# A change to a kernel

A Trainium2 kernel in raw Bass. Each change is traced through the code before it is run; then its result is given, and at the end why.

## The inputs

From the reference program:

~~~python
D_MODEL = 1024
BATCH = 1
SEQ = 256
DEPTH = 1
D_MIX = D_MODEL
D_CONV = D_MIX // 2
D_RET = D_MIX - D_CONV
N_RET_HEADS = 4
RET_HEAD_DIM = D_RET // N_RET_HEADS
CONV_WIDTH = 31
CHUNK = 128
D_FF = ((8 * D_MODEL // 3 + 255) // 256) * 256
D_PLE = 256
ROPE_BASE = 10000.0
EPS = 1e-6
D_IN = 2 * D_CONV + 4 * D_RET
DEPTH_2 = 2
GRID_W = 64
CTX_LEN = 256
N_MIXERS = 2
HEAD_DIM = 64
DA_HEADS = D_MODEL // (2 * HEAD_DIM)
NA_HEADS = D_MODEL // HEAD_DIM
NA_WIN_ROWS = 8
NA_WIN_COLS = 16
D_FF_2 = ((8 * D_MODEL + 3 * 256 - 1) // (3 * 256)) * 256
ROPE_THETA = 10000.0
Q_BLOCK = 128
_drawn_inputs = setup_inputs
def setup_inputs(seed=0):
    out = dict(first_inputs(seed))
    for name, value in second_inputs(seed + 1).items():
        if name != "x":
            out[name + "_2"] = value
    return out
def setup_inputs(seed=0):
    import zlib
    import numpy as np
    out = dict(_drawn_inputs(seed))
    spreads = {}
    factors = {'mix_pre_norm': 4.377,
     'conv_dw_b': 4.599,
     'conv_ln_w': 8.0,
     'conv_ln_b': 8.0,
     'mix_post_norm': 7.416,
     'ffn_pre_norm': 7.502,
     'ffn_post_norm': 8.0,
     'ple_post_norm': 8.0,
     'ada_b_2': 4.408,
     'norm_mix_2': 8.0,
     'norm_ffn_2': 5.067,
     'da_lambda_q1_2': 7.526,
     'da_lambda_k1_2': 8.0,
     'da_subln_2': 8.0,
     'na_rpb_2': 200.0,
     'norm_final_2': 23.274}
    for name, (base, spread) in spreads.items():
        noise = np.random.default_rng([zlib.crc32(name.encode()), seed]).standard_normal(out[name].shape)
        drawn = base * np.exp(spread * noise) if base else spread * noise
        out[name] = __import__('jax').numpy.asarray(drawn.astype(out[name].dtype))
    for name, factor in factors.items():
        out[name] = (out[name] * factor).astype(out[name].dtype)
    return out
~~~

## The kernel

This version passes the check below. Parts that the changes do not touch are left out, as marked.

~~~python
from contextlib import ExitStack
import numpy as np
import concourse.bass as bass
from concourse import mybir
F32 = mybir.dt.float32
F32R = mybir.dt.float32r
BF16 = mybir.dt.bfloat16
ALU = mybir.AluOpType
ACT = mybir.ActivationFunctionType
AX_X = mybir.AxisListType.X
P = 128
D = 1024
KT = D // P
SEQ = 256
NT = 2 * SEQ
# ... lines 16 to 18 left out
HALF = 4
SLOTS = 4
# ... lines 21 to 37 left out
def plan():
    out, step, pair = {}, 0, 0
    for name, steps in PHASES:
        out[name] = ph = Phase(name, step, steps, pair)
        step += steps
        pair += ph.pairs
# ... lines 44 to 49 left out
RET_BANKS = (0, 1, 3, 0)
Q0, QP0 = 2 * PH["q0"].step0, PH["q0"].pair0
V1 = 2 * PH["v1"].step0
CHUNKS, CHUNK = 4, 6
WOVEN = CHUNK * (CHUNKS - 1)
ATT0 = 3 * DA_H
def chunk_unit(n):
    j, m, half = n // CHUNK, n % CHUNK // 2, n % 2
    return Q0 + 8 * m + 2 * j + half
def set_of(w):
    return 1 if w >= WOVEN and w % 2 else 0
CTX_TILES = (range(0, 3), range(3, 6), range(6, KT))
XL_COUNT = {"m0": 6 * KT, "f0": 8 * KT, "m1": 10 * KT, "f1": 11 * KT}
SPREAD = ["pre1", "post1", "fpre1", "fpost1", "ple1", "m0", "f0", "m1", "f1", "final"]
SUMMED = {"post1": "out", "fpost1": "dn", "ple1": "pg", "f0": "wo0", "m1": "dn0", "f1": "wo1", "final": "dn1"}
NORMS = ["pre1", "c0", "post1", "fpre1", "fpost1", "ple1", "m0", "f0", "m1", "f1", "final"]
PCOLS = [("mix_pre", KT), ("mix_post", KT), ("ffn_pre", KT), ("ffn_post", KT), ("ple_post", KT), ("final", KT),
         ("n_mix", 2 * KT), ("n_ffn", 2 * KT), ("ada_b", 96), ("conv_w", CONV_T * CONV_W), ("conv_b", CONV_T),
         ("ln_w", CONV_T), ("ln_b", CONV_T), ("subln", 1), ("lam", 256)]
PAT = {}
_at = 0
for _n, _w in PCOLS:
    PAT[_n] = (_at, _w)
    _at += _w
NPAR = _at
ADA_UNITS = 6 * D // P
# ... lines 76 to 81 stand in the diff
    ADA_WOVEN[_n] = (_per, _slots, _at, _per * PH[_n].pairs)
    _at += _per * PH[_n].pairs
ADA_EARLY = ADA_WOVEN["gu0"][2]
assert _at == 2 * ADA_UNITS and ADA_EARLY == 5 * KT
def ada_row(a):
    return a + (0 if a < 2 * KT or a >= 5 * KT else KT if a < 4 * KT else -2 * KT)
def section(l, part):
    return KT * ([0, 1, 4, 2, 3, 5][part] if l == 0 else part)
def last_tenant(name, s):
    last = None
    for other, (_, slots, a0, units) in ADA_WOVEN.items():
        if other == name:
            return last
        if s < slots:
            last = max(a for a in range(a0, a0 + units) if (a - a0) % slots == s)
def slot_tenants(name, s):
    n = 0
    for other, (_, slots, _, units) in ADA_WOVEN.items():
        if other == name:
            return n
        n += units // slots if s < slots else 0
def build(nc, wall, wada, cond, xin, pin, par, tab, tab_ret, tab_rope, tab_mask, rpb, out):
    with ExitStack() as ctx:
        sems = {}
        def S(name):
            if name not in sems:
                sems[name] = ctx.enter_context(nc.semaphore(name))
            return sems[name]
        base = nc.sbuf_base
        base = (base + 31) // 32 * 32
        limit = nc.sbuf_usable_end
        arena_bytes = (limit - base) // 32 * 32
        ctx.enter_context(nc.sbuf_tensor("arena", [P, arena_bytes // 4], F32))
        cursor = [base]
        def at(name, shape, offset, dt=F32):
            size = 4 * int(np.prod(shape[1:]))
            assert offset + size <= base + arena_bytes, (name, offset + size - base - arena_bytes)
            return nc.alloc_sbuf_tensor_at(name, shape, dt, offset=offset)
        def sb(name, shape, dt=F32):
            o = cursor[0]
            cursor[0] = (o + 4 * int(np.prod(shape[1:])) + 31) // 32 * 32
            return at(name, shape, o, dt)
        class Region:
            def __init__(self, offset, size):
                self.o, self.end = offset, offset + size
            def take(self, name, shape, dt=F32):
                o = self.o
                self.o = (o + 4 * int(np.prod(shape[1:])) + 31) // 32 * 32
                assert self.o <= self.end, (name, self.o - self.end)
                return at(name, shape, o, dt)
        h = sb("h", [P, KT, NT])
        xs_at = cursor[0]
        xh = sb("xh", [P, KT, NT], F32R)
        xl = sb("xl", [P, KT, NT], F32R)
        y = sb("y", [P, KT, NT])
        y_at = cursor[0] - 4 * KT * NT
        raw = sb("raw", [P, SLOTS, HALF, 256])
        wh = sb("wh", [P, SLOTS, HALF, 256], F32R)
        wl = sb("wl", [P, SLOTS, HALF, 256], F32R)
        rstd_at = cursor[0]
        rstd = sb("rstd", [P, SEQ])
        rcol = sb("rcol", [P, NT // P])
        ones = sb("ones", [P, P])
        ident = sb("ident", [P, P])
        mod = sb("mod", [P, 2, 48, 2])
        gsc = sb("gsc", [P, 2, 2, KT, 2])
        lam4 = sb("lam4", [P, 8])
        eps = sb("eps", [P, 1])
        idle = sb("idle", [P, 1])
        big_at = cursor[0]
        BIG = 4 * FT * NT * 2
        assert big_at + BIG <= base + arena_bytes, big_at + BIG - base - arena_bytes
        prm_at = (big_at + BIG + 31) // 32 * 32
        prm = at("prm", [P, NPAR], prm_at)
        sq = at("sq", [P, KT, NT], xs_at)
        yc = at("yc", [P, KT, SEQ], big_at)
# ... lines 158 to 163 stand in the diff
        u = r.take("u", [P, 16, SEQ])
        vb = r.take("vb", [P, 2, 512])
        up = r.take("up", [P, CONV_T, CONV_W - 1 + SEQ])
        cy = r.take("cy", [P, CONV_T, SEQ])
        sw = r.take("sw", [P, 8, SEQ])
        st = r.take("st", [P, RET_H, 384])
        on = r.take("on", [P, 2, RET_H, P])
        dt_ = r.take("dt_", [P, RET_H, 384])
        rcs = r.take("rcs", [P, 2, SEQ])
        ssq = r.take("ssq", [P, 8])
        csb = at("csb", [P, 2, D], big_at + BIG - 8 * D)
        ada = at("ada", [P, ADA_SLOTS, D], big_at + BIG - 8 * D - 4 * D * ADA_SLOTS)
        ada_late = at("ada_late", [P, 2, D], y_at + 8 * D)
        spare = (prm_at + 4 * PAT["lam"][0] + 31) // 32 * 32
        unread = nc.alloc_sbuf_tensor_at("unread", [P, D], BF16, offset=spare)
        assert r.o <= big_at + BIG - 8 * D - 4 * D * ADA_SLOTS and spare + 2 * D <= base + arena_bytes
        mix = at("mix", [P, KT, SEQ], y_at)
        r = Region(big_at + 8 * FT * SEQ, BIG - 8 * FT * SEQ - 4 * D * (ADA_SLOTS + 2))
        ptf = r.take("ptf", [P, 2, SEQ])
        pth = r.take("pth", [P, 2, SEQ], F32R)
        ptl = r.take("ptl", [P, 2, SEQ], F32R)
        ppo = r.take("ppo", [P, KT, SEQ])
        r = Region(big_at, BIG)
        qkp = r.take("qk", [P, KT, 2, NT])
        qk = qkp[:].rearrange("p k m t -> p m k t")
        vv = r.take("vv", [P, 4, D])
# ... lines 190 to 192 left out
        qkl = at("qkl", [P, 2, 2, NT], qkl_at, F32R)
# ... lines 194 to 200 left out
        swh = at("sww", [P, KT, 2, SEQ], y_at)
# ... lines 202 to 208 left out
        sm1 = at("sm1", [P, 4, 8], rstd_at)
        qks = r.take("qks", [P, 2, SEQ + NT], F32R)
        qksl = r.take("qksl", [P, 2, SEQ + NT], F32R)
        o1 = at("o1", [P, 2, D], y_at)
        e1 = at("e1", [P, 2, 2, 512], y_at + 8 * D)
        mask = at("mask", [P, SEQ], y_at + 12 * D)
        ps = ctx.enter_context(nc.psum_tensor("ps", [P, 8, 512], F32))
# ... lines 216 to 220 left out
        bank_free = S("bank_free")
        def sums(name):
            return rstd_ps if name == "c0" else sums_ps
        def pair_banks(j, n, wide=False):
            if n == SEQ and wide:
                return ps[:, 2 * j:2 * j + 2, 0:SEQ]
            if n == SEQ:
                return ps[:, j, :].rearrange("p (a b) -> p a b", a=2)
            return ps[:, 2 * j:2 * j + 2, :]
        def tile_bank(j, o, n, wide=False):
            return ps[:, j, o * SEQ:o * SEQ + SEQ] if n == SEQ and not wide else ps[:, 2 * j + o, 0:n]
# ... lines 232 to 244 left out
        def run(eng, ph, body, peel=0):
# ... lines 246 to 252 left out
        def pair_done(eng, ph, i, pair):
            eng.wait_ge(units_done, i * (2 * ph.body) + (2 * ph.step0 + 2 * ph.per_pair * (pair + 1) + SLOTS))
# ... lines 255 to 291 left out
        def _(sp):
            def load(u_, slot, at_=None):
                sp.wait_ge(lo_ready, u_ + 1)
                sp.dma_start(raw[:, slot, :, :], wall[u_ if at_ is None else at_, :, :, :]).then_inc(landed[slot], 16)
# ... lines 296 to 303 left out
            def swap_halves(j):
                sp.wait_ge(bank_free, QP0 + 3 * j + 2 + 2)
# ... lines 306 to 431 left out
        def _(pool):
            def low(u_, slot):
                pool.wait_ge(hi_ready, u_ + 1)
                nc.gpsimd.tensor_tensor(wl[:, slot, :, :], raw[:, slot, :, :], wh[:, slot, :, :].bitcast(F32),
# ... lines 436 to 446 left out
            def input_lows(src, xh0):
                for k in range(KT):
                    pool.wait_ge(S("xh_ready"), xh0 + k + 1)
                    nc.gpsimd.tensor_tensor(xl[:, k, 0:SEQ], src[:, k, 0:SEQ], xh[:, k, 0:SEQ].bitcast(F32), ALU.subtract)\
# ... lines 451 to 457 left out
            def rotate(head):
                hh, hd = head % 2, head
                pool.wait_ge(bank_free, QP0 + 3 * (head // 2) + 2 + 2)
# ... lines 461 to 474 left out
                nc.gpsimd.tensor_tensor(qkr[:, hh, :, 0:SEQ], qkr[:, hh, :, 0:SEQ], sww[:, :, hd, :], ALU.add)\
# ... lines 476 to 492 left out
            pool.wait_ge(bank_free, PH["v1"].pair0 + 2)
# ... lines 494 to 507 left out
        def _(act):
            def high(u_, n, slot):
                act.wait_ge(landed[slot], n * 16)
                act.wait_ge(units_done, u_ + 1)
                nc.scalar.activation(wh[:, slot, :, :], raw[:, slot, :, :], ACT.Copy).then_inc(hi_ready, 1)
# ... lines 513 to 537 left out
            def square_pair(ph, name, n, p, src=None):
# ... lines 539 to 542 left out
                if src is None:
                    pair_done(act, ph, 0, p)
                    src = pair_banks(p % 2, n)
                elif n == NT and p == 3:
                    for o in range(2):
                        if o == 0:
                            act.wait_ge(S("tile_ready"), 1 + (name == "m1"))
                        else:
                            act.wait_ge(bank_free, ph.pair0 + p + 3)
                        nc.scalar.activation(new[:, o, :], src[:, 2 * p + o, 0:n], ACT.Square).then_inc(S("sq_new"), 1)
                    return
                else:
                    act.wait_ge(bank_free, ph.pair0 + p + 3)
                    src = src[:, 2 * p:2 * p + 2, 0:n]
                nc.scalar.activation(new, src, ACT.Square).then_inc(S("sq_new"), 2)
            def stream_summed(ph, name, n, src=None):
# ... lines 559 to 561 left out
                for j in range(ph.steps):
                    if j or name != "post1":
                        high_step(ph, 0, j)
                    if name == "post1" and j == 0:
                        act.wait_ge(S("p_in"), 16)
                        nc.scalar.activation(pth[:], ptf[:], ACT.Copy).then_inc(S("p_hi"), 1)
# ... lines 568 to 583 left out
            def split(sem, count0, src, n, scale=None, between=None):
                for k in range(KT):
# ... lines 586 to 588 left out
                    nc.scalar.activation(xh[:, k, 0:n], src[:, k, 0:n], ACT.Copy,
                                         scale=1.0 if scale is None else scale[:, k:k + 1]).then_inc(S("xh_ready"), 1)
            def split_shifted(count0, l, shift, n):
                for k in range(KT):
                    act.wait_ge(S("xr_ready"), count0 + k + 1)
                    for c in range(n // SEQ):
                        t = slice(c * SEQ, c * SEQ + SEQ)
                        nc.scalar.activation(xh[:, k, t], y[:, k, t], ACT.Identity,
                                             bias=mod[:, l, section(l, shift) + k, c:c + 1]).then_inc(S("xh_ready"), 1)
            def split_part(count0, l, c, tiles, src):
                for k in tiles:
                    act.wait_ge(S("xr_ready"), count0 + k + 1)
                    nc.scalar.activation(xh[:, k, c * SEQ:c * SEQ + SEQ], src[:, k, :], ACT.Identity,
# ... lines 602 to 613 left out
            def condition_to(banks, parts=(0, 1)):
                for c in parts:
                    nc.scalar.activation(banks[c], csb[:, c, :].rearrange("p (a b) -> p a b", a=2), ACT.Copy)\
                        .then_inc(S("cond_psum"), 1)
            def take(ph, i, j, dst, src, func):
                pair_done(act, ph, i, j)
                act.wait_ge(bank_free, i * 2 + (ph.pair0 + j + 2))
                settled(act)
                nc.scalar.activation(dst, src, func).then_inc(bank_free, 1)
            for i in range(2):
# ... lines 624 to 626 left out
                take(PH["in_u"], i, 0, u[:, 2 * i:2 * i + 2, :], pair_banks(0, SEQ), ACT.Sigmoid)
                high_step(PH["in_u"], i, 1)
            def take_qkg(i):
                gate = isinstance(i, int)
                if gate:
                    act.wait_ge(bank_free, PH["in_f"].pair0 + 4 + 2)
# ... lines 633 to 635 left out
                for j in range(2):
                    high_step(PH["in_f"], i, j)
                    take(PH["in_f"], i, j, u[:, bass.ds(i * 4 + (2 * j + 4), 2), :], pair_banks(j, SEQ),
                         ACT.Silu if gate else ACT.Copy)
# ... lines 640 to 645 left out
            nc.scalar.activation(csb[:], csb[:], ACT.Silu).then_inc(S("cond_ready"), 1)
            act.wait_ge(S("ret_in"), 32)
            nc.scalar.activation(rope_ps, rcs[:], ACT.Copy).then_inc(S("ret_table"), 1)
            for j in range(2):
                high_step(PH["in_v"], 0, j)
                take(PH["in_v"], 0, j, vb[:, :, 256 * j:256 * j + 256],
                     ps[:, 2 * j:2 * j + 1, :].rearrange("p a (b c) -> p (a b) c", b=2), ACT.Copy)
# ... lines 653 to 665 left out
            preload(ACT.Silu)
# ... lines 667 to 671 left out
            for c in range(CONV_T):
                nc.scalar.activation(mix[:, c, :], cy[:, c, :], ACT.Silu, scale=par_ap("ln_w", c, 1),
                                     bias=par_ap("ln_b", c, 1)).then_inc(S("mix_conv"), 1)
                act.wait_ge(S("mix_conv"), c + 1)
                nc.scalar.activation(xh[:, c, 0:SEQ], mix[:, c, :], ACT.Copy).then_inc(S("xh_ready"), 1)
            act.wait_ge(S("mix_ret"), 1)
            for c in range(CONV_T, KT):
                nc.scalar.activation(xh[:, c, 0:SEQ], mix[:, c, :], ACT.Copy).then_inc(S("xh_ready"), 1)
            second_step(PH["out"])
            act.dma_start(ptf[:], pin).then_inc(S("p_in"), 16)
            def take_pp(pair):
                if pair < 3:
                    act.wait_ge(S("pp_ready"), pair + 1)
                else:
                    act.wait_ge(units_done, PP0 + 2 + SLOTS)
                nc.scalar.activation(ppo[:, 2 * pair:2 * pair + 2, :],
                                     ps[:, PP_BANKS[pair], :].rearrange("p (a b) -> p a b", a=2), ACT.Copy).then_inc(S("pp_taken"), 1)
            stream_summed(PH["out"], "post1", SEQ)
            take_pp(0)
            norm("fpre1", h, SEQ, 0)
            split("xr_ready", KT, y, SEQ, None, {2: take_pp, 4: take_pp})
            second_step(PH["gu"])
            take_pp(3)
            def gate_up(ph, n, f0):
                def body(i, ahead=0):
                    for j in range(2):
                        if j >= ahead:
# ... lines 699 to 705 stand in the diff
                if ph.name == "gu1":
                    second_step(ph)
                if ph.name != "gu0":
                    preload(ACT.Silu)
                body(0, 1)
                with act.Fori(1, ph.iters) as i:
                    body(i)
            gate_up(PH["gu"], SEQ, 0)
            stream_summed(PH["dn"], "fpost1", SEQ)
            second_step(PH["pg"])
            split("h_ready", KT, h, SEQ)
            ph = PH["pg"]
            preload(ACT.Sigmoid)
            for p in range(4):
                if p:
                    square_pair(ph, "ple1", SEQ, p - 1, ppo)
                pair_done(act, ph, 0, p)
                nc.scalar.activation(pair_banks(p % 2, SEQ), pair_banks(p % 2, SEQ), ACT.Sigmoid).then_inc(S("sigm_ready"), 1)
                if p < 3:
                    high_step(ph, 0, p + 1)
                if p < 3:
                    split_part(2 * KT, 0, 1, CTX_TILES[p], yc)
            square_pair(ph, "ple1", SEQ, 3, ppo)
            preload(ACT.Sqrt)
            root("ple1", SEQ)
            act.dma_start(rope[:], tab_rope).then_inc(S("rope_in"), 16)
            for l in range(2):
# ... lines 733 to 751 left out
                if l == 0:
# ... lines 753 to 764 left out
                    def probs(w):
# ... lines 766 to 769 left out
                        nc.scalar.activation(pt[:, q, :, :], ps[:, b, :].rearrange("p (a b) -> p a b", a=4), ACT.Copy)\
                            .then_inc(S("pt_ready"), 1)
                    def take_o(w):
                        head, k3, r6, b = w // 3, w % 3, w % 6, 7 - 4 * set_of(w)
                        act.wait_ge(S("pv_done"), w + 1)
                        for t in range(1 if k3 < 2 else 2):
                            settled(act)
                            ins = nc.scalar.activation(qk[:, 0, head, (k3 + t) * P:(k3 + t) * P + P], ps[:, b, t * P:t * P + P],
                                                       ACT.Copy, scale=sm[:, r6, 8 + 2 * t:9 + 2 * t])
# ... lines 779 to 783 left out
                    def out_high(b, t):
                        act.wait_ge(S("o_t"), 4 * b + t + 1)
                        nc.scalar.activation(xh[:, 4 * b:4 * b + 4, t * P:t * P + P],
                                             ps[:, 4 + t, :].rearrange("p (a b) -> p a b", a=4), ACT.Copy,
# ... lines 788 to 816 left out
                else:
                    def nprobs(v):
                        for m in range(2):
                            act.wait_ge(S("npt_psum"), v * 2 + (m + 5))
                            act.wait_ge(S("npv_done"), v + 2)
                            nc.scalar.activation(pt1[:, m, :, :], ps[:, 4 + m, :].rearrange("p (a b) -> p a b", a=4), ACT.Copy)\
                                .then_inc(S("npt_ready"), 1)
                    def out_high(b):
                        for t in range(2):
                            act.wait_ge(S("no_t"), 2 * b + t + 1)
                            nc.scalar.activation(xh[:, 4 * b:4 * b + 4, t * P:t * P + P].rearrange("p a (r c) -> p a r c", c=64),
                                                 ps[:, t + 2 * b, :].rearrange("p (a r c) -> p a r c", a=4, c=64)[:, :, :, ::-1],
                                                 ACT.Copy).then_inc(S("oh_ready"), 1)
# ... lines 830 to 838 left out
                            for m in range(2):
                                nc.scalar.activation(e1[:, q, m, :], ps[:, 2 * q + m, :], ACT.Exp, bias=sm1[:, w, 2 + m:3 + m],
                                                     accum_out=sm1[:, w, 4 + m:5 + m]).then_inc(S("ne_ready"), 1)
                    steps(act, KT // 2, 4, 2, step)
                    out_high(1)
                n = NT if l == 0 else SEQ
                stream_summed(PH[f"wo{l}"], f"f{l}", n, h)
                split_shifted((4 + 3 * l) * KT, l, 3, n)
                if l == 0:
                    for half in range(2):
                        condition_to(csb_late, (half,))
                        if half:
                            preload(ACT.Silu)
                        u_ = 2 * (PH["gu0"].step0 + 1) + half
                        high(u_, u_ // SLOTS + 1, u_ % SLOTS)
                gate_up(PH[f"gu{l}"], n, FT * (l + 1))
                stream_summed(PH[f"dn{l}"], ("m1", "final")[l], n, h)
        @block.tensor
        def _(pe):
            def unit_ready(ph, i, j, half):
                c = 2 * (ph.step0 + j) + half
                pe.wait_ge(lo_ready, i * (2 * ph.body) + (c + 1 + SLOTS))
                return c % SLOTS
            def banks_ready(ph, i, pair):
                pe.wait_ge(bank_free, i * 2 + (ph.pair0 + pair + 1))
            def three(o, wa, wb, xa, xb, start, stop):
# ... lines 865 to 870 stand in the diff
                        pair = j // ph.per_pair
                        if j % ph.per_pair == 0:
                            banks_ready(ph, i, pair)
                        for half in range(2):
                            slot = unit_ready(ph, i, j, half)
                            k0 = 2 * HALF * (j % ph.per_pair) + HALF * half
                            for o in range(2):
                                c = slice(o * P, o * P + P)
                                if within and isinstance(i, int) and (i, j) == (0, 0) and (half, o) in within:
                                    within[half, o]()
                                for kk in range(min(HALF, ktiles - k0)):
                                    k = k0 + kk
# ... lines 883 to 888 stand in the diff
                run(pe, ph, body, ph.iters - 1 if within else 0)
            def tokens(ph, tiles):
                def body(i):
                    for j in range(2):
                        banks_ready(ph, i, j)
                        for half in range(2):
                            slot = unit_ready(ph, i, j, half)
                            for t in range(tiles):
                                o = ps[:, 2 * j + t // 2, (t % 2) * 256:(t % 2) * 256 + 256]
                                for kk in range(HALF):
                                    k = HALF * half + kk
                                    xa, xb = xh[:, k, t * P:t * P + P], xl[:, k, t * P:t * P + P]
                                    s0, s1_ = k == 0 and t % 2 == 0, k == KT - 1
                                    nc.tensor.matmul(o, xa, wh[:, slot, kk, :], start=s0, stop=False, skip_group_check=True)
                                    nc.tensor.matmul(o, xb, wh[:, slot, kk, :], start=False, stop=False, skip_group_check=True)
                                    mm = nc.tensor.matmul(o, xa, wl[:, slot, kk, :], start=False, stop=s1_,
                                                          skip_group_check=True)
                            mm.then_inc(units_done, 1)
                run(pe, ph, body)
            def wide_tokens(ph, within):
                for n in range(8):
                    u_, block, quarter = V1 + n, n // 4, n % 4
                    pe.wait_ge(lo_ready, u_ + 1 + SLOTS)
                    for t in range(4):
                        if n == 0 and t % 2 == 0:
                            pe.wait_ge(bank_free, ph.pair0 + 1 + t // 2)
                        o = ps[:, 4 * block + t, :]
                        for kk in range(2):
                            k = 2 * quarter + kk
                            xa, xb = xh[:, k, t * P:t * P + P], xl[:, k, t * P:t * P + P]
                            wa, wb = wh[:, u_ % SLOTS, kk::2, :], wl[:, u_ % SLOTS, kk::2, :]
                            nc.tensor.matmul(o, xa, wa, start=k == 0, stop=False, skip_group_check=True)
                            nc.tensor.matmul(o, xb, wa, start=False, stop=False, skip_group_check=True)
                            mm = nc.tensor.matmul(o, xa, wb, start=False, stop=k == KT - 1, skip_group_check=True)
# ... lines 923 to 925 left out
            def keep_busy(count, bank):
                for _ in range(count):
                    nc.tensor.matmul(ps[:, bank, 0:SEQ], filler[:, 0:P], filler, start=True, stop=True, skip_group_check=True)
            filler = ones[:].bitcast(BF16)
            def norm_sum(name, n, t0=0, waiting=(0, 0, 0)):
# ... lines 931 to 934 left out
                def column(part, first, last):
                    for t in tokens_:
                        mm = nc.tensor.matmul(sums(name)[:, t:t + 1], part[:, t * P:t * P + P], ones[:, 0:1],
                                              start=first and t == tokens_[0], stop=last, skip_group_check=True)
                    return mm
                if name in SUMMED:
# ... lines 941 to 943 left out
                    pe.wait_ge(bank_free, PH[SUMMED[name]].pair0 + 5)
# ... lines 945 to 977 left out
            pe.wait_ge(bank_free, PH["out"].pair0 + 2)
# ... lines 979 to 1013 left out
            def project_p(pair):
                b = PP_BANKS[pair]
                for o in range(2 * pair, 2 * pair + 2):
# ... lines 1017 to 1020 left out
                if pair < 3:
# ... lines 1022 to 1026 left out
            flat = [(wh[:, s, :, :].rearrange("p a b -> p (a b)"), wl[:, s, :, :].rearrange("p a b -> p (a b)")) for s in slots]
# ... lines 1028 to 1040 left out
            for l in range(2):
# ... lines 1042 to 1047 left out
                if l == 0:
                    def project(n, part):
                        pair, m, half = n // 2, n % CHUNK // 2, n % 2
                        slot, b = (Q0 + n) % SLOTS, 2 * (pair % 2)
                        if part == 0:
                            if half == 0:
                                pe.wait_ge(bank_free, QP0 + pair + 1)
                            pe.wait_ge(lo_ready, Q0 + n + 1 + SLOTS)
                        if m < 2:
                            c = slice(part * P, part * P + P)
                            for kk in range(HALF):
                                k = HALF * half + kk
                                if part == 0 and pair == 0:
                                    pe.wait_ge(S("xl_ready"), XL_COUNT["m0"] - KT + k + 1)
                                mm = three(ps[:, b + part, :], wh[:, slot, kk, c], wl[:, slot, kk, c], xh[:, k, :], xl[:, k, :],
                                           k == 0, k == KT - 1)
                        else:
                            for t in range(2 * part, 2 * part + 2):
                                o = ps[:, b + part, (t % 2) * 256:(t % 2) * 256 + 256]
                                for kk in range(HALF):
                                    k = HALF * half + kk
                                    xa, xb = xh[:, k, t * P:t * P + P], xl[:, k, t * P:t * P + P]
                                    nc.tensor.matmul(o, xa, wh[:, slot, kk, :], start=k == 0 and t % 2 == 0, stop=False,
                                                     skip_group_check=True)
                                    nc.tensor.matmul(o, xb, wh[:, slot, kk, :], start=False, stop=False, skip_group_check=True)
                                    mm = nc.tensor.matmul(o, xa, wl[:, slot, kk, :], start=False, stop=k == KT - 1,
                                                          skip_group_check=True)
                        if part == 1:
                            mm.then_inc(units_done, 1)
                    def reuse(w, sem, each):
                        if w == WOVEN + 1:
                            pe.wait_ge(bank_free, PH["wo0"].pair0 + 2)
                        elif w:
                            pe.wait_ge(S(sem), each * (w if w <= WOVEN else w - 1))
                    def scores(w):
# ... lines 1083 to 1088 left out
                        for queries, keys, to in blocks:
                            for term, (q_, k_) in enumerate(((qkh, qkh), (qkh, qkl), (qkl, qkh))):
                                for m in range(2):
                                    rows = slice(64 * m, 64 * m + 64)
                                    mm = nc.tensor.matmul(ps[:, b + m, to], q_[rows, hh, 0, queries], k_[rows, hh, 1, keys],
                                                          start=term == 0, stop=term == 2, skip_group_check=True)
# ... lines 1095 to 1102 left out
                    def values(w):
                        q, head, k3, b = w % 2, w // 3, w % 3, 7 - 4 * set_of(w)
                        reuse(w, "o_taken", 1)
                        pe.wait_ge(bank_free, QP0 + 3 * (head // 2) + 3 + 2)
# ... lines 1107 to 1146 left out
                else:
# ... lines 1148 to 1154 left out
                    def nvalues(v, tile, q):
                        pe.wait_ge(S("no_taken"), v + 1)
                        for m in range(2):
                            pe.wait_ge(S("npt_ready"), v * 2 + (m + 3))
                            for c in range(4):
                                mm = nc.tensor.matmul(ps[:, 6 + q, 64 * m:64 * m + 64], pt1[:, m, c, :],
                                                      v1[:, c, bass.ds(tile * P + 64 * m, 64)],
                                                      start=m == 0 and c == 0, stop=c == 3, skip_group_check=True)
                        mm.then_inc(S("npv_done"), 1)
                    def nscores(i, w):
# ... lines 1165 to 1168 left out
                        for term, (q_, k_) in enumerate(((qks, qks), (qks, qksl), (qksl, qks))):
                            for m in range(2):
                                rows = slice(64 * m, 64 * m + 64)
                                mm = nc.tensor.matmul(ps[:, 2 * q + m, :], q_[rows, b, t * P:t * P + P], k_[rows, b, SEQ:],
                                                      start=term == 0, stop=term == 2, skip_group_check=True)
                        mm.then_inc(S("ns_ready"), 1)
                    def first_scores():
                        pe.wait_ge(bank_free, PH["v1"].pair0 + 4)
# ... lines 1177 to 1184 left out
                    def step(i, w):
# ... lines 1186 to 1192 left out
                        if first and w == 2:
                            pe.wait_ge(bank_free, PH["wo1"].pair0 + 2)
# ... lines 1195 to 1210 left out
        def _(dve):
            link = Link(dve, "dve_link")
            V = nc.vector
            for name, n in (("ada_used", ADA_SLOTS), ("bank_free", 2), ("f_lo", 2), ("osq_done", 2), ("npt_ready", 2), ("no_taken", 2)):
# ... lines 1215 to 1228 left out
            def scale_in(src, n, gain):
                def scaled(k):
                    V.tensor_tensor(y[:, k, 0:n], src[:, k, 0:n], rstd_ps[:, 0:n], ALU.mult).then_inc(S("xr_ready"), 1)
                def low(k):
                    xh_count[0] += 1
                    dve.wait_ge(S("xh_ready"), xh_count[0])
                    V.scalar_tensor_tensor(xl[:, k, 0:n], y[:, k, 0:n], gain[:, k:k + 1], xh[:, k, 0:n].bitcast(F32),
                                           ALU.mult, ALU.subtract).then_inc(S("xl_ready"), 1)
                lagged(scaled, low, 4)
            def modulate(l, w, n):
# ... lines 1239 to 1244 left out
                def low(k):
                    for c, t in enumerate(parts):
                        xh_count[0] += 1
                        dve.wait_ge(S("xh_ready"), xh_count[0])
                        V.scalar_tensor_tensor(xl[:, k, t], y[:, k, t], mod[:, l, section(l, 3 * w) + k, c:c + 1],
                                               xh[:, k, t].bitcast(F32), ALU.add, ALU.subtract).then_inc(S("xl_ready"), 1)
                lagged(scaled, low, 2)
            def modulate_part(l, c, tiles, lows, to):
                t = slice(c * SEQ, c * SEQ + SEQ)
                tiles, lows = list(tiles), list(lows)
                for n_ in range(max(len(tiles), len(lows))):
# ... lines 1256 to 1258 left out
                    for k in lows[n_:n_ + 1]:
                        if k is None:
                            continue
                        xh_count[0] += 1
                        dve.wait_ge(S("xh_ready"), xh_count[0])
                        V.scalar_tensor_tensor(xl[:, k, t], to[:, k, :], mod[:, l, section(l, 0) + k, c:c + 1],
                                               xh[:, k, t].bitcast(F32), ALU.add, ALU.subtract).then_inc(S("xl_ready"), 1)
# ... lines 1266 to 1286 left out
            def modulation(l, parts, gains):
                last_row = l * ADA_UNITS + max(section(l, part) for part in parts) + KT
                dve.wait_ge(ada_used, last_row + ADA_SLOTS)
                for part in parts:
                    rows = mod[:, l, section(l, part):section(l, part) + KT, :]
                    ins = V.tensor_tensor(rows, rows, par_ap("ada_b", l * ADA_UNITS + KT * part, KT).unsqueeze(2)
                                          .to_broadcast([P, KT, 2]), ALU.add)
                    if part == parts[-1]:
                        link(ins)
                for w, name in enumerate(("n_mix", "n_ffn")):
                    if 1 + 3 * w in parts:
                        o = section(l, 1 + 3 * w)
                        V.scalar_tensor_tensor(gsc[:, l, w, :, :], mod[:, l, o:o + KT, :], 1.0,
                                               par_ap(name, l * KT, KT).unsqueeze(2).to_broadcast([P, KT, 2]),
                                               ALU.add, ALU.mult).then_inc(S("gsc_ready"), 1)
                dve.wait_ge(S("gsc_ready"), gains)
            def low_tile(src, n, k):
                xh_count[0] += 1
                dve.wait_ge(S("xh_ready"), xh_count[0])
                V.tensor_tensor(xl[:, k, 0:n], src[:, k, 0:n], xh[:, k, 0:n].bitcast(F32), ALU.subtract)\
# ... lines 1307 to 1310 left out
            def add_normed(src, gain):
# ... lines 1312 to 1314 left out
                def add(k):
                    post[0] += 1
                    dve.wait_ge(S("post_scaled"), post[0])
                    V.tensor_tensor(h[:, k, 0:SEQ], h[:, k, 0:SEQ], src[:, k, 0:SEQ], ALU.add).then_inc(S("h_ready"), 1)
                lagged(scaled, add, 1)
            def add_squares(name, n, p):
                new, acc = square_sums(name, n)
                dve.wait_ge(S("sq_new"), 8 * list(SUMMED).index(name) + 2 * p + 2)
                if n == NT:
                    if p:
                        link(V.tensor_tensor(acc, acc, new[:, 0, :], ALU.add))
                        V.tensor_tensor(acc, acc, new[:, 1, :], ALU.add).then_inc(S("acc_ready"), 1)
                        dve.wait_ge(S("acc_ready"), 3 * list(SUMMED).index(name) + p + 1)
                    else:
                        V.tensor_tensor(acc, new[:, 0, :], new[:, 1, :], ALU.add).then_inc(S("acc_ready"), 1)
                        dve.wait_ge(S("acc_ready"), 3 * list(SUMMED).index(name) + 1)
                    return
                if p:
                    link(V.tensor_tensor(acc_ps, new[:, 0, :], acc_ps, ALU.add))
                else:
                    link(V.tensor_copy(acc_ps, new[:, 0, :]))
                if p < 2:
                    V.tensor_tensor(acc_ps, new[:, 1, :], acc_ps, ALU.add).then_inc(S("acc_ready"), 1)
                else:
                    V.tensor_tensor(acc, new[:, 1, :], acc_ps, ALU.add).then_inc(S("acc_ready"), 1)
                dve.wait_ge(S("acc_ready"), 3 * list(SUMMED).index(name) + p + 1)
            post = [0]
            def take(ph, n, dst):
                def body(i):
                    for j in range(2):
                        pair_done(dve, ph, i, j)
                        V.tensor_scalar(dst[:, bass.ds(i * 4 + 2 * j, 2), 0:n], pair_banks(j, n), 1.0, None, ALU.mult)\
                            .then_inc(bank_free, 1)
                run(dve, ph, body)
            def take_summed(ph, dst, norm):
                for p in range(4):
# ... lines 1351 to 1357 left out
                    V.tensor_scalar(dst[:, 2 * p:2 * p + 2, 0:SEQ], pair_banks(p % 2, SEQ), 1.0, None, ALU.mult)\
                        .then_inc(bank_free, 1)
            def take_tokens(ph, tiles, dst):
                def body(i):
                    for j in range(2):
                        condition(ph, i, j)
                        pair_done(dve, ph, i, j)
                        V.tensor_scalar(dst[:, :, bass.ds(i * 512 + 256 * j, 256)],
                                        ps[:, 2 * j:2 * j + tiles // 2, :].rearrange("p a (b c) -> p (a b) c", b=2),
                                        1.0, None, ALU.mult).then_inc(bank_free, 1)
                run(dve, ph, body)
            def take_wide(block, dst):
                dve.wait_ge(units_done, V1 + 4 * (block + 1) + SLOTS)
                for t in range(0, 4, 2):
                    V.tensor_scalar(dst[:, t:t + 2, 512 * block:512 * block + 512], ps[:, 4 * block + t:4 * block + t + 2, :],
                                    1.0, None, ALU.mult).then_inc(bank_free, 1)
            def take_gated(ph, n, l, w, norm):
                for p in range(4):
                    condition(ph, p // 2, p % 2)
                    if p:
                        add_squares(norm, n, p - 1)
                    pair_done(dve, ph, 0, p)
                    for o in range(2):
                        k = 2 * p + o
                        for c in range(n // SEQ):
                            t = slice(c * SEQ, c * SEQ + SEQ)
                            row = section(l, 2 + 3 * w) + k
                            ins = V.scalar_tensor_tensor(h[:, k, t], tile_bank(p % 2, o, n)[:, t], mod[:, l, row, c:c + 1],
                                                         h[:, k, t], ALU.mult, ALU.add)
                        if n == NT and p == 3 and o == 0:
                            ins.then_inc(S("tile_ready"), 1)
                    ins.then_inc(bank_free, 1)
            def gate_up(ph, n, f0):
                def body(i):
# ... lines 1392 to 1399 stand in the diff
                                        fh[n][:, f1, :].rearrange("p a b -> p (a b)").bitcast(F32),
                                        ALU.subtract).then_inc(S("f_lo"), 1)
                run(dve, ph, body)
            recip("pre1", SEQ)
            dve.wait_ge(S("prm_in"), 16)
            scale_in(h, SEQ, par_ap("mix_pre"))
            dve.wait_ge(S("xl_ready"), KT)
            for m in range(2):
                V.tensor_tensor(y[:, m, 0:64], par_ap("lam", 128 * m, 64), par_ap("lam", 128 * m + 64, 64), ALU.mult)\
                    .then_inc(S("lam_mul"), 1)
            dve.wait_ge(S("lam_mul"), 2)
            V.tensor_reduce(lam4[:, 0:2], y[:, 0:2, 0:64], AX_X, ALU.add).then_inc(S("lam_dot"), 1)
            ph = PH["in_u"]
            cw0 = PAT["conv_w"][0]
            def take_gated_half(i):
                pair_done(dve, ph, i, 1)
                dve.wait_ge(bank_free, ph.pair0 + 2 * i + 3)
                V.tensor_tensor(up[:, 2 * i:2 * i + 2, CONV_W - 1:], pair_banks(1, SEQ), u[:, 2 * i:2 * i + 2, :],
                                ALU.mult).then_inc(bank_free, 1)
            def taps(i, t0, t1):
                done = 2 * CONV_W * i
                def tap(t, t_):
                    for c in (2 * i, 2 * i + 1):
                        dve.wait_ge(S("conv_tap"), t * 2 + (2 * t_ + done + c % 2 - 1))
                        V.scalar_tensor_tensor(conv_ps[:, c, :], up[:, c, bass.ds(t + t_, SEQ)],
                                               prm[:, bass.ds(t + (t_ + cw0 + c * CONV_W), 1)],
                                               conv_ps[:, c, :], ALU.mult, ALU.add).then_inc(S("conv_tap"), 1)
# ... lines 1427 to 1431 left out
            for i in range(2):
                if i == 0:
                    take_gated_half(0)
                dve.wait_ge(bank_free, ph.pair0 + 2 * i + 4)
                for c in (2 * i, 2 * i + 1):
                    V.tensor_scalar(conv_ps[:, c, :], up[:, c, 0:SEQ], par_ap("conv_w", c * CONV_W, 1), par_ap("conv_b", c, 1),
                                    ALU.mult, ALU.add).then_inc(S("conv_tap"), 1)
# ... lines 1439 to 1445 left out
                for c in (2 * i, 2 * i + 1):
                    dve.wait_ge(S("conv_tap"), 2 * CONV_W * i + 2 * last + c % 2 - 1)
                    V.scalar_tensor_tensor(cy[:, c, :], up[:, c, last:last + SEQ], par_ap("conv_w", c * CONV_W + last, 1),
                                           conv_ps[:, c, :], ALU.mult, ALU.add).then_inc(S("conv_tap"), 1)
# ... lines 1450 to 1452 left out
            for n_, c in enumerate((0, 4, 2, 6)):
# ... lines 1454 to 1458 left out
                V.tensor_tensor(at_u, turned_ps, sw[:, tiles, :], ALU.add).then_inc(S("ret_roped"), 1)
# ... lines 1460 to 1465 left out
            for c in range(CONV_T):
                ins = V.scalar_tensor_tensor(cy[:, c, :], ps[:, 2, 0:SEQ], -1.0 / 512, cy[:, c, :], ALU.mult, ALU.add)
# ... lines 1468 to 1470 left out
            V.tensor_reduce(ssq[:], on[:].rearrange("p a b c -> p (a b) c"), AX_X, ALU.add).then_inc(S("ret_ssq"), 1)
# ... lines 1472 to 1478 left out
            link(V.tensor_scalar(lam4[:, 5:6], lam4[:, 4:5], -LAM_INIT, None, ALU.add))
# ... lines 1480 to 1506 left out
            for p in range(4):
# ... lines 1508 to 1510 left out
                V.tensor_tensor(ppo[:, 2 * p:2 * p + 2, :], ppo[:, 2 * p:2 * p + 2, :], pair_banks(p % 2, SEQ), ALU.mult)\
                    .then_inc(bank_free, 1)
# ... lines 1513 to 1516 left out
            for l in range(2):
# ... lines 1518 to 1522 left out
                if l == 0:
                    def take_pair(pair):
                        j, m, b = pair // 3, pair % 3, 2 * (pair % 2)
                        dve.wait_ge(units_done, Q0 + 2 * pair + 2 + SLOTS)
                        src = ps[:, b:b + 2, :]
                        if m < 2:
                            V.tensor_scalar(qk[:, m, 2 * j:2 * j + 2, :], src, 1.0, None, ALU.mult).then_inc(bank_free, 1)
                        else:
                            V.tensor_scalar(vv[:, :, 256 * j:256 * j + 256], src.rearrange("p a (b c) -> p (a b) c", b=2),
                                            1.0, None, ALU.mult).then_inc(bank_free, 1)
# ... lines 1533 to 1545 left out
                    def combine(w):
# ... lines 1547 to 1553 left out
                        for t in range(tiles):
                            c = slice(0, 512) if k3 < 2 else slice(t * 256, t * 256 + 256)
                            ins = V.scalar_tensor_tensor(e2[:, q, 0, c], e2[:, q, 1, c], sm[:, r6, 9 + 2 * t:10 + 2 * t],
                                                         e2[:, q, 0, c], ALU.mult, ALU.add)
# ... lines 1558 to 1577 left out
                    def out_low(b):
                        for t in range(4):
                            dve.wait_ge(S("oh_ready"), 4 * b + t + 1)
                            x_ = (slice(None), slice(4 * b, 4 * b + 4), slice(t * P, t * P + P))
                            V.scalar_tensor_tensor(xl[x_], ps[:, 4 + t, :].rearrange("p (a b) -> p a b", a=4),
                                                   par_ap("subln"), xh[x_].bitcast(F32), ALU.mult, ALU.subtract)\
                                .then_inc(S("ol_ready"), 1)
                    modulation(0, (3, 4, 2), 2)
                    for pair in range(CHUNK // 2):
                        take_pair(pair)
# ... lines 1588 to 1611 left out
                else:
                    def take_query(p):
                        pair_done(dve, PH["q1"], 0, p)
                        src = pair_banks(p % 2, SEQ, True).rearrange("p a (r c) -> p a r c", c=64)[:, :, :, ::-1]
                        to = q1[:, 2 * p:2 * p + 2, :].rearrange("p a (r c) -> p a r c", c=64)
                        V.tensor_scalar(to, src, 0.125, None, ALU.mult).then_inc(bank_free, 1)
# ... lines 1618 to 1625 left out
                    for t in range(2):
                        V.tensor_tensor(bias[:, t, :, :], bias[:, t, :, :], mask[:].unsqueeze(1).to_broadcast([P, NA_H, SEQ]),
                                        ALU.add).then_inc(S("masked"), 1)
                    def nmax(i, w):
# ... lines 1630 to 1632 left out
                        pair = ps[:, 2 * q:2 * q + 2, :]
                        link(V.tensor_tensor(pair[:, :, 0:SEQ], pair[:, :, 0:SEQ], bias[:, t, heads, :], ALU.add))
                        link(V.tensor_reduce(sm1[:, r4, 0:2], pair, AX_X, ALU.max))
# ... lines 1636 to 1643 left out
                    def out_low(b):
                        for t in range(2):
                            dve.wait_ge(S("oh_ready"), 8 + 2 * b + t + 1)
                            x_ = (slice(None), slice(4 * b, 4 * b + 4), slice(t * P, t * P + P))
                            V.tensor_tensor(xl[x_].rearrange("p a (r c) -> p a r c", c=64),
                                            ps[:, t + 2 * b, :].rearrange("p (a r c) -> p a r c", a=4, c=64)[:, :, :, ::-1],
                                            xh[x_].bitcast(F32).rearrange("p a (r c) -> p a r c", c=64),
# ... lines 1651 to 1766 left out
~~~

## The check

Each version is built for the chip and then run in the instruction-level simulator with its race detector on. The run must end, and the outputs must be finite and agree with the reference within bounds. A version can fail by a data race, a semaphore race, a deadlock, NaN or inf, wrong values, a read of memory that it has not written, or a refusal by the build. The simulator fills memory that was never written with NaN and refuses most reads of bytes that still belong to an earlier tile.

## Change 1, to the kernel above

~~~diff
--- before.py
+++ after.py
@@ -76,6 +76,7 @@
 ADA_SLOTS = 4
 ADA_WOVEN = {"out": (3, 3, 0, 6)}
 OUT_ROWS = ((0, 1, 2), (3,), (4,), (5,))
+JOINED = ('gu1',)
 IN_U = (0, 1, 4, 5, 2, 3, 6, 7)
 _at = 6
 for _n, _per, _slots in (("gu", 1, 2), ("dn", 3, 3), ("gu0", 2, 2), ("dn0", 3, 2)):
@@ -158,6 +159,8 @@
         fh = {SEQ: at("fh1", [P, FT, SEQ], big_at, F32R), NT: at("fh2", [P, FT, NT], big_at, F32R)}
         fl = {SEQ: at("fl1", [P, FT, SEQ], big_at + 4 * FT * SEQ, F32R),
               NT: at("fl2", [P, FT, NT], big_at + 4 * FT * NT, F32R)}
+        xhl = at("xhl", [P, 2, KT, NT], xs_at, F32R)
+        sf = at("sf", [P, 2, 2, NT], y_at)
         sil = at("sil", [P, 2, NT], y_at)
         ft = at("ft", [P, 2, NT], y_at + 8 * NT)
         r = Region(big_at, BIG)
@@ -699,7 +702,12 @@
                             high_step(ph, i, j)
                         pair_done(act, ph, i, j)
                         act.wait_ge(S("f_lo"), i * 2 + (f0 + j + 1))
-                        nc.scalar.activation(sil[:, j, 0:n], tile_bank(j, 0, n), ACT.Silu).then_inc(S("silu_ready"), 1)
+                        if ph.name in JOINED:
+                            nc.scalar.activation(sf[:, :, j, SEQ:NT], ps[:, 2 * j:2 * j + 2, SEQ:NT], ACT.Copy)\
+                                .then_inc(S(f"small_{ph.name}"), 1)
+                            act.wait_ge(S(f"joined_{ph.name}"), i * 2 + (j + 1))
+                        nc.scalar.activation(sil[:, j, 0:n], tile_bank(j, 0, n, ph.name in JOINED), ACT.Silu)\
+                            .then_inc(S("silu_ready"), 1)
                         act.wait_ge(bank_free, i * 2 + (ph.pair0 + j + 3))
                         settled(act)
                         nc.scalar.activation(fh[n][:, i * 2 + j, :], ft[:, j, 0:n], ACT.Copy).then_inc(S("f_hi"), 1)
@@ -865,6 +873,10 @@
                 nc.tensor.matmul(o, wa, xa, start=start, stop=False, skip_group_check=True)
                 nc.tensor.matmul(o, wa, xb, start=False, stop=False, skip_group_check=True)
                 return nc.tensor.matmul(o, wb, xa, start=False, stop=stop, skip_group_check=True)
+            def joined(o, wa, wb, k):
+                nc.tensor.matmul(o, wa, xhl[:, :, k, 0:SEQ], start=k == 0, stop=False, skip_group_check=True)
+                return nc.tensor.matmul(o[:, SEQ:2 * SEQ], wb, xh[:, k, 0:SEQ], start=False, stop=k == KT - 1,
+                                        skip_group_check=True)
             def features(ph, n, a=xh, b=xl, ktiles=KT, fresh=None, wide=False, within=None):
                 def body(i):
                     for j in range(ph.body):
@@ -883,6 +895,9 @@
                                     if fresh and o == 0 and pair == 0:
                                         sem, n0, each = fresh
                                         pe.wait_ge(S(sem), n0 + each * (k + 1))
+                                    if ph.name in JOINED:
+                                        mm = joined(ps[:, 2 * pair + o, :], wh[:, slot, kk, c], wl[:, slot, kk, c], k)
+                                        continue
                                     mm = three(tile_bank(pair, o, n, wide), wh[:, slot, kk, c], wl[:, slot, kk, c],
                                                a[:, k, 0:n], b[:, k, 0:n], k == 0 and (n == NT or wide or o == 0), k == ktiles - 1)
                             mm.then_inc(units_done, 1)
@@ -1392,8 +1407,13 @@
                     for j in range(2):
                         condition(ph, i, j)
                         dve.wait_ge(S("f_lo"), i * 2 + (f0 + j + 1))
+                        if ph.name in JOINED:
+                            dve.wait_ge(S(f"small_{ph.name}"), i * 2 + (j + 1))
+                            V.tensor_tensor(pair_banks(j, n, True), pair_banks(j, n, True), sf[:, :, j, SEQ:NT], ALU.add)\
+                                .then_inc(S(f"joined_{ph.name}"), 1)
                         dve.wait_ge(S("silu_ready"), i * 2 + (f0 + j + 1))
-                        V.tensor_tensor(ft[:, j, 0:n], sil[:, j, 0:n], tile_bank(j, 1, n), ALU.mult).then_inc(bank_free, 1)
+                        V.tensor_tensor(ft[:, j, 0:n], sil[:, j, 0:n], tile_bank(j, 1, n, ph.name in JOINED), ALU.mult)\
+                            .then_inc(bank_free, 1)
                         dve.wait_ge(S("f_hi"), i * 2 + (f0 + j + 1))
                         f1 = bass.ds(i * 2 + j, 1)
                         V.tensor_tensor(fl[n][:, f1, :].rearrange("p a b -> p (a b)"), ft[:, j, 0:n],
~~~

### Trace

1. The hunks in order:
- `JOINED = ('gu1',)` is a new constant.
- `xhl` [P,2,KT,NT] F32R at `xs_at` and `sf` [P,2,2,NT] fp32 at `y_at` are new names over old bytes.
- ScalarE `gate_up`: for gu1 it copies `ps[:, 2j:2j+2, SEQ:NT]` to `sf`, increments `small_gu1`, waits on `joined_gu1`, and takes Silu from `tile_bank(j, 0, n, True)`.
- TensorE: a new `joined`, two matmuls per k.
- `features`: gu1 calls `joined` on bank `2 * pair + o` and skips `three`.
- VectorE `gate_up`: waits on `small_gu1`, adds `sf` into `ps[:, 2j:2j+2, 0:SEQ]`, increments `joined_gu1`, and multiplies from bank 2j+1.

2. Does `xhl` really cover xh and xl? `xh` holds 4·8·512 = 16384 bytes, a multiple of 32, and `sb` starts each tensor at a rounded cursor. So `xl` starts at xs_at+16384. `xhl[:, 1, k, 0]` lies 4096 elements after `xhl[:, 0, k, 0]`, which is the same 16384 bytes. Index 0 is xh and index 1 is xl, both F32R. The step fits a 16-bit field.

3. Arithmetic. Matmul one streams [xh_k | xl_k], 512 columns, with wa: columns 0:256 gain wa·xh and columns 256:512 gain wa·xl. Matmul two adds wb·xh to 256:512. The sum of the halves is the three products of `three`. An output [P,512] with a moving operand [P,2,256] has the same form as `wide_tokens`, where `wh[:, u_ % SLOTS, kk::2, :]` feeds `ps[:, 4 * block + t, :]`. One output fills one 2 KiB bank.

4. Flags. `start=k == 0` comes once per bank per unit pair, at half 0, kk 0, and covers the full bank. Tile o=1 lies in another bank, so its start cannot clear o=0's bits. Under the Trainium skill's PSUM page, the start clears the bank's bits and sets those of the columns it writes. Matmul two without start then accumulates on 256:512. Columns 0:256 never receive a stop; the same page gives `last_mm` no observable effect, and the call has `skip_group_check=True`. No fault there.

5. Banks. gu1 was narrow: pair j in bank j. It now takes 2j and 2j+1. For unit 0, `banks_ready` asks `bank_free >= pair0 + 1`. With the preset of 2, this proves all earlier pairs but the last free. The last pair of wo1 (p=3) is narrow and sits in bank 1, which `take_gated` reads through `tile_bank(p % 2, o, n)`. Now gu1's unit 0, o=1 writes bank 1. Can it arrive before that read? Its inputs come from norm f1 over all of h, including tiles 6 and 7 written by the p=3 read. VectorE issues `modulate` after `take_gated`, and each `xl` tile follows a product with `rstd_ps`, itself a result of those squares. TensorE must have `xl_ready` before reading xl; the `fresh` branch stands before the `joined` call and is not skipped by the `continue`. The gu1 call is left out, so the exact argument is not visible, but the old path read the same xl under the same wait. The dependence orders the bank 1 read first.

6. Banks 2 and 3 are first written by unit 1. Their previous printed use in layer 1 is `ps[:, t + 2 * b, :]` with b=1, read by `out_high(1)` and `out_low(1)`. Those feed wo1's inputs, long before. The homes of `sums_ps`, `rstd_ps` and `acc_ps` are left out. f1's statistics are finished before the last xl tile, and unit 0 has consumed all eight tiles before unit 1 starts. That order holds whichever bank they use.

7. Leaving gu1: D_FF is 2816, so FT = 22 and there are 11 trips. Unit 21 has j=1, banks 2 and 3. dn1's pair 0 uses bank 0 and its wait proves unit 20 (banks 0, 1) free. dn1's pair 1 uses bank 1, also unit 20's. The last pair can remain in banks 2 and 3 without conflict.

8. Does `sf` cross `sil` or `ft`? In bytes from y_at: sil[j] is 2048j to 2048j+1024; ft[j] is 4096+2048j to +1024. `sf[:, 0, j, SEQ:NT]` is 2048j+1024 to 2048j+2048, and `sf[:, 1, j, SEQ:NT]` is 4096+2048j+1024 to +2048. They interleave without overlap. `y[:, k, 0:SEQ]` takes only the first 1024 bytes of each 2048 and is disjoint too. `e1` and `mask` start at 8192 and 12288, past sf's 8192 bytes. `o1` does overlap, but its values were transposed for wo1's inputs, before gu1's `pair_done`.

9. Semaphore run. Let u = 2i+j. ScalarE: `pair_done`, then f_lo >= f0+u+1, copy, small becomes u+1, wait joined >= u+1. VectorE: same f_lo threshold, small >= u+1, add, joined becomes u+1, then silu_ready.
- u=0: the f_lo preset of 2 covers it; small 1, joined 1.
- u=11: f_lo requires the low of unit 9, same j; small 12, joined 12.
- u=21: 22 and 22.
Each semaphore has one writer and one increment per unit, starting at zero and used only by gu1. No cycle appears: the copy needs only TensorE and f_lo of u-2, and the add needs only the copy.

10. Reuse of `sf[:, :, j]`: the copy of unit u overwrites what the add of u-2 read. That add raised `joined`, Silu followed, then the multiply, f_hi, and f_lo, which the copy awaited. Ordered by completion.

11. PSUM collisions. ScalarE's copy of banks 2j and 2j+1 ends before the add, by `small`. The add ends before Silu on bank 2j, by `joined`. The multiply on bank 2j+1 waits `silu_ready`, so it sees the completed add as well, despite both being on VectorE. TensorE works meanwhile on the other two banks, and returns after `bank_free` of u-2.

12. Legality. The add has one PSUM input and one SBUF input, [P,2,256] each, and writes fp32. The multiply has sil in SBUF and ps in PSUM. ScalarE reads PSUM and writes SBUF. All are allowed. The new tensors lie inside existing regions, so no space is added.

13. Weighing: no step ended in a fault. The riskiest new access is unit 0's write of bank 1, closed by the data dependence through `xl_ready`, with `sem, n0, each = fresh` and its wait still ahead of `joined`. The remaining doubt is in omitted lines: the gu1 call and the `settled` helper. The forecast is a run that ends with matching values.

Verdict before the run: it passes the check (chance of passing: 88 in 100).

### Result

The version read memory that it had not written, or went out of bounds.

~~~text
RuntimeError: Attempt to read data for sbuf tensor xhl_72 (id: 30) accessed memory that's potentially conflicting with
  - xh_50 (line 120, 
~~~

## Trying a fix

The message refuses a read through `xhl_72`, because the bytes are potentially conflicting with `xh_50`; the text is cut after "line 120, ". The only reads of `xhl` are in `joined`, at `xhl[:, :, k, 0:SEQ]`. Yet ScalarE writes its index 0 through `xh` and VectorE its index 1 through `xl`; nothing writes through `xhl`. The change's `at("xhl", ...)` made a third tensor over bytes owned by the other two. Step 2's addresses are right, but equal addresses do not transfer ownership. One tensor has to own all 32768 bytes, with both names as its views, so that `xl` is cured as well. Copying into `xhl` would need room and waits. `sf` is written and read under its own name and needs no such mending.

~~~diff
--- before.py
+++ after.py
@@ -133,6 +133,7 @@
         h = sb("h", [P, KT, NT])
         xs_at = cursor[0]
-        xh = sb("xh", [P, KT, NT], F32R)
-        xl = sb("xl", [P, KT, NT], F32R)
+        xhl = sb("xhl", [P, 2, KT, NT], F32R)
+        xh = xhl[:, 0, :, :]
+        xl = xhl[:, 1, :, :]
         y = sb("y", [P, KT, NT])
         y_at = cursor[0] - 4 * KT * NT
@@ -160,5 +161,4 @@
         fl = {SEQ: at("fl1", [P, FT, SEQ], big_at + 4 * FT * SEQ, F32R),
               NT: at("fl2", [P, FT, NT], big_at + 4 * FT * NT, F32R)}
-        xhl = at("xhl", [P, 2, KT, NT], xs_at, F32R)
         sf = at("sf", [P, 2, 2, NT], y_at)
         sil = at("sil", [P, 2, NT], y_at)
~~~

Writes through both views now belong to the tensor that `joined` reads. The cursor still advances 32768 bytes, so every later offset stays. `qk` already shows that a view can be sliced again. Remaining risks are a left-out use that needs a tensor rather than a view, `sq` still sharing the first half, the interleaved `sf`, and columns 0:256 that see a start but no stop. These are modest beside the cured ownership fault. Chance of passing: 80 in 100.

The patched version passed the check.

The run bears out the ownership cause and rules out, for this check, the forecast's worries about left-out uses of `xh`, `sf` and the missing stop. The patched version was not run on a chip. It only quiets the check: the same instructions use the same addresses, and no wait or part of the change is lost. "a third tensor" miscounts: `sq = at("sq", [P, KT, NT], xs_at)` already names the first half.

## Why change 1 failed

The deciding rule comes from the check's text and the message: in most reads, bytes must be read through the tensor that wrote them. Before the change, `three` read the high and low halves through the same tensors that ScalarE and VectorE had written, so each read met its own owner. `sq` lay over the first half too, but gu1 did not read through it.

A chip would likely be unharmed (not run). An operand is a start address with steps and counts, as the Trainium skill's SBUF page describes it, and these are equal in both versions. Only the checker objects.

The trace in hindsight. Step 2 went wrong. It asked "Does `xhl` really cover xh and xl?", computed the offset of 16384 bytes correctly, and took matching addresses as enough. It never asked who writes those bytes under the name `xhl` before `joined` reads them. The check's own text says that most reads of bytes that belong to an earlier tile are refused.

Step 12 looked at engines, memories and space but again not at ownership. Step 13 consequently ranked the bank 1 write as the riskiest access, though the read of `xhl` was the one that failed. The patched version leaves that bank write, the missing stop and the interleaved `sf` as they were, and passes.

Step 9 is loose at u=0. The threshold is f0+1 = 45, so the preset of 2 needs 43 earlier `f_lo` increments beside it. The 44 from the earlier phases supply them, and the conclusion stands.

To carry over. When a change adds a tensor over bytes that already have names, check who last wrote the bytes before each read under the new name. If that write went through another tensor, this simulator refuses most such reads, even when address, layout, dtype and ordering all match. A view of the tensor that wrote them counts as that tensor.
